# A change to a kernel

A Trainium2 kernel in Tile. Each change is traced through the code before it is run; then its result is given, and at the end why.

## The inputs

From the reference program:

~~~python
D_MODEL = 1024
BATCH = 1
SEQ = 512
DEPTH = 1
D_MIX = D_MODEL
HEAD_DIM = 64
ATTN_WIDTH = D_MIX // 2
CONV_WIDTH = D_MIX - ATTN_WIDTH
N_HEADS = ATTN_WIDTH // HEAD_DIM
N_KV_HEADS = 2
GQA_GROUP = N_HEADS // N_KV_HEADS
KV_WIDTH = N_KV_HEADS * HEAD_DIM
N_CONV_GROUPS = CONV_WIDTH // HEAD_DIM
WINDOW = 128
CONV_K = 3
IN_WIDTH = ATTN_WIDTH + 2 * KV_WIDTH + 3 * CONV_WIDTH
N_KEYS = 128
N_EXPERTS = N_KEYS * N_KEYS
PEER_HEADS = 8
PEER_TOPK = 16
D_KEY = 256
D_HALF = D_KEY // 2
PEER_CHUNK = 128
EPS = 1e-6
NEG = -1e30
DEPTH_2 = 2
N_MIXERS = 2
MLA_HEADS = 8
MLA_Q_LORA = 256
MLA_KV_LORA = 256
MLA_NOPE = 128
MLA_ROPE = 64
MLA_V = 128
ROPE_THETA = 10000.0
Q_BLOCK = 128
HGRN_HEADS = 8
HGRN_DK = D_MODEL // HGRN_HEADS
HGRN_DV = D_MODEL // HGRN_HEADS
HGRN_CHUNK = 64
D_FF = ((8 * D_MODEL // 3 + 255) // 256) * 256
D_PLE = 256
LN_EPS = 1e-5
RMS_EPS = 1e-6
DEEPNORM_ALPHA = (2 * DEPTH_2) ** 0.25
DEEPNORM_BETA = (8 * DEPTH_2) ** -0.25
_drawn_inputs = setup_inputs
def setup_inputs(seed=0):
    out = dict(first_inputs(seed))
    for name, value in second_inputs(seed + 1).items():
        if name != "x":
            out[name + "_2"] = value
    return out
def setup_inputs(seed=0):
    import zlib
    import numpy as np
    out = dict(_drawn_inputs(seed))
    spreads = {}
    factors = {'norm1_g': 3.454,
     'b_in': 3.007,
     'attn_sinks': 8.0,
     'attn_out_g': 5.021,
     'conv_out_g': 5.349,
     'b_out': 4.044,
     'norm2_g': 4.016,
     'final_g': 3.237,
     'mla_q_norm_2': 8.0,
     'mla_kv_norm_2': 8.0,
     'hgrn_lb_logits_2': 8.0,
     'hgrn_out_norm_2': 5.839}
    for name, (base, spread) in spreads.items():
        noise = np.random.default_rng([zlib.crc32(name.encode()), seed]).standard_normal(out[name].shape)
        drawn = base * np.exp(spread * noise) if base else spread * noise
        out[name] = __import__('jax').numpy.asarray(drawn.astype(out[name].dtype))
    for name, factor in factors.items():
        out[name] = (out[name] * factor).astype(out[name].dtype)
    return out
~~~

## The kernel

This version passes the check below. Parts that the changes do not touch are left out, as marked.

~~~python
import itertools
from contextlib import ExitStack
import numpy as np
import concourse.bass as bass
import concourse.tile as tile
from concourse import mybir
from concourse.masks import make_identity
F32 = mybir.dt.float32
F16 = mybir.dt.float16
F32R = mybir.dt.float32r
I32 = mybir.dt.int32
U32 = mybir.dt.uint32
# ... lines 13 to 17 left out
def _kn(w, ncol):
    K, N = w.shape
# ... lines 20 to 22 left out
def _kh(w, kk):
    K, N = w.shape
# ... lines 25 to 51 left out
def _layout(i):
# ... lines 53 to 90 left out
    ks = 512 + (np.arange(64) + 32) % 64
# ... lines 92 to 121 left out
    blk = np.zeros((128, 128), f)
# ... lines 123 to 133 left out
class _Kernel:
    def __init__(self, tc, a, dbg=None):
        self.tc, self.nc, self.a, self.dbg = tc, tc.nc, a, dbg or (lambda *x: None)
    def psum(self, na, nv, nt):
        self.banks.close()
        E = lambda n, b: self.banks.enter_context(self.tc.tile_pool(name=n, bufs=b, space=PSUM))
        self.psa, self.psv = E("psa", na), E("psv", nv)
        self.pst = E("pst", nt) if nt else None
    def col(self, name, j=0, n=1):
        o = _COLAT[name][0] + j
        return self.cols[:, o:o + n]
# ... lines 145 to 148 left out
    def brow(self, pool, name, tag="row", bufs=1):
        return self.bcast_row(pool, self.a["rows"][_ROWS.index(name)], 1024, "brow", tag, bufs)
    def split(self, full, h, l, eng="act", pool=False):
        nc = self.nc
        if eng == "act":
            nc.scalar.activation(h, full, AF.Copy)
        else:
            nc.vector.tensor_copy(h, full)
        (nc.gpsimd if pool else nc.vector).tensor_tensor(l, full, h.bitcast(F32), ALU.subtract)
    def wload(self, src, pool=False):
        n = src.shape[-1]
        raw = self.wpool.tile([128, n], F32, tag="raw", name="raw", bufs=4)
        self.nc.sync.dma_start(raw, src)
        wh = self.wpool.tile([128, n], F32R, tag="wh", name="wh", bufs=5)
        wl = self.wpool.tile([128, n], F32R, tag="wl", name="wl", bufs=5)
        self.split(raw, wh, wl, pool=pool)
        return wh, wl
    def mm3(self, out, A, B, first, last):
        nc = self.nc
# ... lines 168 to 181 stand in the diff
        n0 = 0
# ... lines 183 to 189 stand in the diff
                    if k == K - 1:
                        consume(n, pn)
                    yield
            n0 = ns[-1] + 1
    def gemm_tm_steps(self, xs, halves, consume, ramp=1, pool=0):
        K = len(xs)
        for n, chunks in enumerate(halves):
            ws = []
            for i, src in enumerate(chunks):
                wh, wl = self.wload(src, n == 0 and i < pool)
                wh = wh.rearrange("p (k n) -> p k n", n=512)
                wl = wl.rearrange("p (k n) -> p k n", n=512)
                ws += [(wh[:, k, :], wl[:, k, :]) for k in range(wh.shape[1])]
            t0 = 0
            while t0 < 4:
                ts = range(t0, min(4, t0 + (ramp if n == 0 and t0 == 0 else 1)))
                ps = [self.psv.tile([128, 512], F32, tag="v", name="psv") for _ in ts]
                for k in range(K):
                    for t, pt in zip(ts, ps):
                        s = slice(t * 128, t * 128 + 128)
                        self.mm3(pt, (xs[k][0][:, s], xs[k][1][:, s]), ws[k], k == 0, k == K - 1)
                        if k == K - 1:
                            consume(n, t, pt)
                        yield
                t0 = ts[-1] + 1
    def gemm_fm(self, *args, **kw):
        for _ in self.gemm_fm_steps(*args, **kw):
            pass
    def gemm_tm(self, *args, **kw):
        for _ in self.gemm_tm_steps(*args, **kw):
            pass
    def rstd(self, out, ss, scale, eps_tile):
        self.nc.scalar.activation(out, ss, AF.Sqrt, bias=eps_tile, scale=scale)
        self.nc.vector.reciprocal(out, out)
    def to_fm(self, xn, A, B, n=8, keep=None, ks=None):
        nc = self.nc
        xs = []
        for k in ks or range(n):
            pt = self.pst.tile([128, 512], F32, tag="t", name="pt")
            for t in range(4):
                nc.tensor.transpose(pt[:, t * 128:(t + 1) * 128], xn[t][:, k * 128:(k + 1) * 128],
                                    self.ident)
# ... lines 232 to 246 stand in the diff
                pt = self.pst.tile([128, 512], F32, tag="t", name="ptk")
# ... lines 248 to 254 stand in the diff
            j = self.work.tile([128, d], F32, tag="sq", name="sq", bufs=1)
            ss = self.small.tile([128, 1], F32, tag="ss", name="ss", bufs=4)
            nc.scalar.activation(j, x[t], AF.Square, accum_out=ss)
# ... lines 258 to 299 stand in the diff
        with tc.tile_pool(name="m0", bufs=1) as p:
            xt = []
            for t in range(4):
                x = self.res.tile([128, 1024], F32, tag="res", name="x", bufs=4)
                nc.sync.dma_start(x, a["x"][t * 128:(t + 1) * 128, :])
                xt.append(x)
            self.sc = self.const.tile([128, 8], F32, name="sc")
            nc.scalar.activation(self.sc, self.col("c", 0, 8), AF.Silu)
            swmask = p.tile([128, 256], F32, name="swmask")
            nc.sync.dma_start(swmask, a["k_swmask"])
            blk = p.tile([128, 128], F32, name="blk")
            nc.sync.dma_start(blk, a["k_blk64"])
# ... lines 312 to 338 stand in the diff
                    nc.scalar.activation(o, ps, AF.Identity, bias=b)
                    qk[n] = o
                elif n == 5:
                    o = p.tile([128, 512], F32, tag="cv0", name="vfm", bufs=2)
                    nc.scalar.activation(o, ps, AF.Identity, bias=b)
                    pt = self.pst.tile([128, 512], F32, tag="t", name="ptv")
                    for t in range(4):
                        nc.tensor.transpose(pt[:, t * 128:(t + 1) * 128], o[:, t * 128:(t + 1) * 128],
                                            self.ident)
                    nc.vector.tensor_copy(vt.rearrange("p a b -> p (a b)"), pt)
                    for blkn in range(4):
                        self.sw_block(p, blkn, qk, vt, swmask, sinks, oall)
                else:
                    j, g = divmod(n - 6, 3)
                    if g < 2:
                        o = p.tile([128, 512], F32, tag=f"cv{g}", name=f"cv{g}", bufs=2 - g)
# ... lines 355 to 377 stand in the diff
            mix = list(zip(mixh, mixl)) + self.sw_finish(p, oall)
            gate1 = ada["gate1"]
            bo = self.brow(p, "b_out", "b4", 4)
            nc.vector.tensor_tensor(bo, bo, gate1, ALU.mult)
            for t in range(4):
# ... lines 383 to 390 stand in the diff
                nc.vector.tensor_tensor(x1[t][:, s], x1[t][:, s], tmp, ALU.add)
            self.gemm_tm(mix,
                         [[a["w_out"][n, c] for c in range(4)] for n in range(2)], consume2, ramp=3)
            A2 = self.const.tile([128, 8], F32, name="A2")
            nc.vector.tensor_tensor(A2, ada["s2p"], self.col("norm2_g", 0, 8), ALU.mult)
# ... lines 396 to 398 left out
            self.xs2 = self.to_fm(self.rms_tokens(x1, p), A2, ada["B2"], keep=self.h2)
    def sw_block(self, p, n, qk, vt, swmask, sinks, oall):
        nc = self.nc
        W = 128 if n == 0 else 256
        lo = max(0, (n - 1) * 128)
        nb = W // 128
        po = self.psv.tile([128, 512], F32, tag="v", name="po")
        for g in range(2):
# ... lines 407 to 417 stand in the diff
            nm = self.small.tile([128, 4], F32, tag="nm4", name="nm4", bufs=2)
            nc.vector.tensor_scalar(nm, m, -1.0, None, ALU.mult)
            es = self.small.tile([128, 4], F32, tag="es4", name="es4", bufs=2)
            nc.vector.tensor_tensor(es, sk, m, ALU.subtract)
            nc.scalar.activation(es, es, AF.Exp)
            sm = self.small.tile([128, 4], F32, tag="sm4", name="sm4", bufs=2)
            for h in range(4):
                nc.scalar.activation(S[:, h, :W], S[:, h, :W], AF.Exp, bias=nm[:, h:h + 1],
# ... lines 426 to 440 stand in the diff
                sm[:, :, None].to_broadcast([128, 4, 64]), ALU.mult)
    def sw_finish(self, p, oall):
        nc = self.nc
        out = []
        ss = self.small.tile([128, 32], F32, name="ss32")
        for n in range(4):
            sq = p.tile([128, 1024], F32, tag="b4", name="osq", bufs=4)
            nc.scalar.activation(sq[:, 0:512], oall[:, n, :], AF.Square)
            nc.vector.tensor_reduce(ss[:, n * 8:(n + 1) * 8], sq[:, 0:512].rearrange("p (h d) -> p h d", d=64), AX.X, ALU.add)
        self.rstd(ss, ss, 1.0 / 64, self.eps6)
        o3 = oall.rearrange("p n (h d) -> p (n h) d", d=64)
        nc.vector.tensor_tensor(o3, o3, ss[:, :, None].to_broadcast([128, 32, 64]), ALU.mult)
        for j in range(4):
            pt = self.pst.tile([128, 512], F32, tag="t", name="pto")
            for n in range(4):
                nc.tensor.transpose(pt[:, n * 128:(n + 1) * 128], oall[:, n, j * 128:(j + 1) * 128], self.ident)
            g = self.col("attn_out_g", j)
            full = self.work.tile([128, 512], F32, tag="full", name="fullo", bufs=2)
            nc.vector.tensor_scalar(full, pt, g, None, ALU.mult)
            h = self.xpool.tile([128, 512], F32R, tag="xh", name="xh", bufs=8)
            l = self.xpool.tile([128, 512], F32R, tag="xl", name="xl", bufs=8)
            self.split(full, h, l)
            out.append((h, l))
        return out
    def expert_in(self, e2, pool=False):
        wh, wl = self.wload(self.a["peer_u"][e2], pool)
        ps = self.psa.tile([128, 512], F32, tag="a", name="psu")
        for k in range(8):
            s = slice(k * 128, k * 128 + 128)
            h, l = self.xs2[k]
            self.mm3(ps[:, :384], (wh[:, s], wl[:, s]), (h[:, 128:], l[:, 128:]), k == 0, k == 7)
        return ps[:, :384]
    def top16(self, v, i, s):
        nc = self.nc
        for r in range(2):
            e = slice(r * 8, r * 8 + 8)
            nc.vector.max(v[:, e], s)
            nc.vector.max_index(i[:, e], v[:, e], s)
            if r == 0:
                nc.vector.match_replace(s, v[:, e], s, -3.0e38)
    def peer_route(self, p, G, fill, step):
# ... lines 482 to 487 left out
        nc.vector.tensor_copy(iotae, iota[:, :, None].to_broadcast([128, 128, BT]))
        iotaj = p.tile([128, 16, 16], F16, name="iotaj")
        nc.vector.tensor_copy(iotaj, iota[:, 0:16, None].to_broadcast([128, 16, 16]))
# ... lines 491 to 497 stand in the diff
                nc.sync.dma_start(qT["k"].rearrange("p a b -> p (a b)"), a["keys"][:, n * 128:(n + 2) * 128])
            o = self.work.tile([128, 512], F32, tag="full", name="qT", bufs=2)
            nc.scalar.activation(o, ps, AF.Copy)
# ... lines 501 to 522 stand in the diff
            g = p.tile([128, 8, 16], F32, tag="g", name="g", bufs=2)
            nc.vector.tensor_tensor(g, sc, sc[:, :, 0:1].to_broadcast([128, 8, 16]), ALU.subtract)
            nc.scalar.activation(g, g, AF.Exp)
            sm = self.small.tile([128, 8], F32, tag="gs", name="gs", bufs=2)
# ... lines 527 to 539 stand in the diff
                for hh in range(2):
                    hs = slice(hh * 4, hh * 4 + 4)
                    ib = p.tile([128, 4, 16, 16], F16, tag="ib", name="ib", bufs=1)
                    nc.scalar.activation(ib, I[x][:, t, hs, :, None].to_broadcast([128, 4, 16, 16]), AF.Copy)
                    eq = p.tile([128, 4, 16, 16], F16, tag="eq", name="eq", bufs=1)
                    nc.vector.tensor_tensor(eq, iotaj[:, None].to_broadcast([128, 4, 16, 16]),
                                            af[:, hs, None, :].to_broadcast([128, 4, 16, 16]), ALU.is_equal)
                    nc.vector.tensor_tensor(eq, eq, ib, ALU.mult)
                    for w in (8, 4, 2):
                        nc.vector.tensor_tensor(eq[:, :, 0:w], eq[:, :, 0:w], eq[:, :, w:2 * w], ALU.add)
                    nc.vector.tensor_tensor(e[:, hs], eq[:, :, 0], eq[:, :, 1], ALU.add)
                    fill(2.2, 0.0)
                es.append(e.rearrange("p h k -> p (h k)"))
            fill(1.5, 0.3)
            if t == 0:
                ef = p.tile([128, 128], F32, tag="ef", name="ef", bufs=1)
                for dst, hi, lo in ((self.ui, es[0], es[1]), (self.vi, es[1], es[0])):
# ... lines 557 to 562 stand in the diff
                nc.tensor.transpose(pt[:, n * 128:(n + 1) * 128], src, self.ident)
            eT = p.tile([128, 4, 128], F16, tag="eT", name="eT", bufs=2)
            nc.vector.tensor_copy(eT[:, 0:2], pt[:, 0:256].rearrange("p (a b) -> p a b", a=2))
            g14 = p.tile([128, 128], F32, tag="g14", name="g14", bufs=1)
# ... lines 567 to 569 left out
            for c in range(4):
                gt = p.tile([128, 128, 32], F32, tag="gt", name="gt", bufs=2)
                for q in range(32 // BT):
                    t0 = c * 32 + q * BT
                    b = [eT[:, x, None, t0:t0 + BT].to_broadcast([128, 128, BT]) for x in range(4)]
# ... lines 575 to 579 left out
                    for r0 in range(0, BT, 4):
                        pg = self.psv.tile([128, 4, 128], F32, tag="v", name="pg")
                        for r in range(4):
                            nc.tensor.matmul(pg[:, r], o1[:, :, r0 + r], oh[:, :, r0 + r], start=True, stop=False)
                            nc.tensor.matmul(pg[:, r], o1[:, :, r0 + r], ol[:, :, r0 + r], start=False, stop=True)
                        o = q * BT + r0
# ... lines 586 to 592 stand in the diff
        au = p.tile([128, 128], F32, name="au")
        junk = p.tile([128, 1024], F16, name="junk")
        def row(table, idx, j):
            r = self.res.tile([128, 1024], F32, tag="res", name="row", bufs=4)
# ... lines 597 to 600 left out
        for j in range(128):
            r = row(a["peer_u_rows"], self.ui, j)
            nc.vector.scalar_tensor_tensor(junk, r, 1.0, self.h2, ALU.mult, ALU.mult, accum_out=au[:, j:j + 1])
            yield
        nc.scalar.activation(au, au, AF.Gelu)
        nc.vector.tensor_tensor(au, au, self.g0, ALU.mult)
        for j in range(128):
# ... lines 608 to 610 left out
            else:
                nc.vector.scalar_tensor_tensor(w, r, au[:, j:j + 1], w, ALU.mult, ALU.add)
            yield
    def peer(self):
        tc, nc, a = self.tc, self.nc, self.a
        NT = 384
        self.ui = self.keep.tile([128, 128], U32, name="ui")
        self.vi = self.keep.tile([128, 128], U32, name="vi")
        self.g0 = self.keep.tile([128, 128], F32, name="g0")
        with tc.tile_pool(name="peerd", bufs=1, space=DRAM) as pd, tc.tile_pool(name="p0", bufs=1) as p0:
# ... lines 621 to 624 left out
            AD = []
            y0 = self.work.tile([128, 1024], F32, tag="sq", name="y0", bufs=1)
            gat = self.gathered(p0, y0)
            given = [0]
            def step():
                if next(gat, self) is not self:
                    given[0] += 1
# ... lines 632 to 638 stand in the diff
                    spent[0] += 0.0
                    spent[1] += 3.95
                def fill(vector, tensor):
                    spent[0] += vector
                    spent[1] += tensor
                    while spent[1] < spent[0] and len(AD) < 128:
                        early()
                def rstep():
                    step()
                    fill(1.15, 0.0)
                self.peer_route(p, G, fill, rstep)
                while len(AD) % 8:
                    early()
            NE = len(AD)
            self.psum(2, 1, 0)
            with tc.tile_pool(name="p2", bufs=1) as p:
# ... lines 655 to 661 stand in the diff
                    due[0] += n
                    with tc.issue_after(mul.ins):
                        while due[0] >= 1.0:
                            step()
                            due[0] -= 1.0
                for gi, e0 in enumerate(groups):
                    if gi % 2 == 0:
                        g = p.tile([128, 12, 8, 32], F32, tag="g", name="g", bufs=2)
                        for c in range(12):
                            nc.sync.dma_start(g[:, c].rearrange("p e t -> p (e t)"),
                                              G[c][:, e0 * 32:(e0 + 8) * 32])
                    ws = []
                    for e in range(4):
                        e2 = e0 + e
                        ga = p.tile([128, NT], F32, tag="ga", name="ga", bufs=7)
                        if e2 < NE:
                            nc.sync.dma_start(ga, AD[e2])
                        else:
                            nc.scalar.activation(ga, self.expert_in(e2), AF.Gelu)
                        mul = nc.vector.tensor_tensor(
                            ga.rearrange("p (c t) -> p c t", t=32), ga.rearrange("p (c t) -> p c t", t=32), g[:, :, gi % 2 * 4 + e, :], ALU.mult)
                        h = p.tile([128, NT], F32R, tag="wgh", name="wgh", bufs=8)
# ... lines 684 to 693 left out
                    if gi == ng - 2:
# ... lines 695 to 697 left out
                        for t in range(4):
                            x1.append(self.res.tile([128, 1024], F32, tag="res", name="x1", bufs=4))
# ... lines 700 to 715 left out
                        tmp = self.work.tile([128, 512], F32, tag="full", name="tmp", bufs=2)
# ... lines 717 to 745 left out
    def proj_ln(self, p, ks, w, y):
        nc = self.nc
        z = [p.tile([128, 1024], F32, tag="b4", name="z", bufs=4) for _ in range(4)]
        def consume(n, t, ps):
            s = slice(n * 512, n * 512 + 512)
            nc.vector.scalar_tensor_tensor(z[t][:, s], y[t][:, s], _ALPHA, ps, ALU.mult, ALU.add)
        self.gemm_tm(ks, [[self.a[w][n, c] for c in range(4)] for n in range(2)], consume, ramp=3)
        return self.ln_tokens(z)
    def mla(self):
        tc, nc, a = self.tc, self.nc, self.a
        with tc.tile_pool(name="mla", bufs=1) as p:
            xn = self.rms_tokens(self.x1, p)
            xs = self.to_fm(xn, self.col("final_g", 0, 8), None)
# ... lines 759 to 768 left out
                    j = self.work.tile([128, 1024], F32, tag="sq", name="sq", bufs=1)
# ... lines 770 to 804 left out
            sc = float(np.float32(192.0 ** -0.5))
            for h in range(8):
                rb = (h % 2) * 64
                po = self.psv.tile([128, 512], F32, tag="v", name="po")
                for i in range(4):
                    W = (i + 1) * 128
# ... lines 811 to 819 left out
                    E = p.tile([128, 512], F32, tag="cn", name="E", bufs=4)
# ... lines 821 to 827 left out
                    et = p.tile([128, 512], F32, tag="rp0", name="et", bufs=2)
# ... lines 829 to 869 left out
    def ffn_ple(self, j, last):
        tc, nc, a = self.tc, self.nc, self.a
        with tc.tile_pool(name="ffn", bufs=1) as p:
            y, xs = self.y, self.xs
# ... lines 874 to 904 left out
            for k in range(2):
                raw = p.tile([128, 512], F32, tag="sg", name="pT", bufs=2)
# ... lines 907 to 932 left out
    def hgrn(self):
        tc, nc, a = self.tc, self.nc, self.a
        with tc.tile_pool(name="hg", bufs=1) as p:
# ... lines 936 to 955 left out
            xs = self.to_fm(y, None, None)
# ... lines 957 to 959 left out
            K, Q, F, gt = {}, {}, {}, {}
# ... lines 961 to 990 left out
            def finish(h0, h1):
                r = ss[:, :, h0:h1]
                self.rstd(r, r, 1.0 / 128, self.eps6)
                for t in range(4):
                    o3 = v[t][:, h0 * 128:h1 * 128].rearrange("p (h d) -> p h d", d=128)
                    nc.vector.tensor_tensor(o3, o3, ss[:, t, h0:h1, None].to_broadcast([128, h1 - h0, 128]), ALU.mult)
                    for n in range(2):
                        lo, hi = max(h0 * 128, n * 512), min(h1 * 128, n * 512 + 512)
# ... lines 999 to 1005 left out
            for i in range(4):
                count = (96, 48, 48, 32)[i]
                due = [0.0]
                def fill():
                    due[0] += count / 8 + 1e-6
                    while due[0] >= 1.0:
                        next(stream, None)
                        due[0] -= 1.0
# ... lines 1014 to 1021 left out
    def hgrn_pair(self, p, i, q, k, f, v, ss, masks, fill):
        nc = self.nc
        A = p.tile([128, 2, 512], F32, tag="A", name="A", bufs=2)
# ... lines 1025 to 1034 left out
        tot, at = flat(f), 0
        for li, m in enumerate(_LEVELS):
            nb = 512 // m
# ... lines 1038 to 1057 left out
        for h in range(2):
# ... lines 1059 to 1065 left out
            po = self.psv.tile([128, 512], F32, tag="v", name="pho")
            S = None
            for c in range(4):
# ... lines 1069 to 1072 left out
                if c < 3:
                    pn = self.pst.tile([128, 512], F32, tag="t", name="pS")
                    nc.tensor.matmul(pn[:, :128], kT[:, s], v[c][:, hs])
                    Sn = p.tile([128, 128], F32, tag="S", name="S", bufs=4)
# ... lines 1077 to 1081 left out
                    S = Sn
# ... lines 1083 to 1087 left out
    def run(self, stop=99):
        tc, nc, a = self.tc, self.nc, self.a
        with ExitStack() as st:
            E = st.enter_context
            self.const = E(tc.tile_pool(name="const", bufs=1))
            self.small = E(tc.tile_pool(name="small", bufs=2))
            self.work = E(tc.tile_pool(name="work", bufs=2))
            self.wpool = E(tc.tile_pool(name="wring", bufs=3))
            self.xpool = E(tc.tile_pool(name="xs", bufs=8))
            self.res = E(tc.tile_pool(name="res", bufs=4))
            front = E(ExitStack())
            self.keep = front.enter_context(tc.tile_pool(name="keep", bufs=1))
            self.banks = E(ExitStack())
            self.psum(3, 3, 2)
            self.ident = self.const.tile([128, 128], F32, name="ident")
            make_identity(nc, self.ident)
            self.ones = self.const.tile([128, 128], F32, name="ones")
# ... lines 1105 to 1134 left out
~~~

## The check

Each version is built for the chip and then run in the instruction-level simulator with its race detector on. The run must end, and the outputs must be finite and agree with the reference within bounds. A version can fail by a data race, a semaphore race, a deadlock, NaN or inf, wrong values, a read of memory that it has not written, or a refusal by the build. The simulator fills memory that was never written with NaN and refuses most reads of bytes that still belong to an earlier tile. Tile gives a tile its slot at its first write; tiles of one tag take their slots in the order in which the code first writes them, while other ready work may be reordered; a deadlock over slots is found when the kernel is built. The race detector takes semaphore waits and drains, with what follows from them, as order. Queue order serves between TensorE's matmuls and transposes, except in the row-tile case below; on another engine it does not order a compute instruction's write after an earlier compute instruction's read, whatever the distance. It also counts as data races, when nothing orders them, two engines on one PSUM bank and 32-partition quadrant, reads included; two matmuls from different row tiles of one tiling mode into one bank and quadrant; and two Pool instructions in which different Q7 cores both read or both write the same 16 partitions, the cores being counted from each operand's start partition. A wait on an engine's compute instruction covers its earlier compute instructions. Most reads of SBUF or PSUM bytes last written under another tensor's name are refused, padding included.

## Change 1, to the kernel above

~~~diff
--- before.py
+++ after.py
@@ -168,14 +168,14 @@
         nc.tensor.matmul(out, A[0], B[0], start=first, stop=False)
         nc.tensor.matmul(out, A[0], B[1], start=False, stop=False)
         nc.tensor.matmul(out, A[1], B[0], start=False, stop=last)
-    def gemm_fm_steps(self, xs, chunks, consume, ramp=1, pool=0):
+    def gemm_fm_steps(self, xs, chunks, consume, ramp=1, pool=0, ws=()):
         K = len(xs)
         nm = chunks[0].shape[-1] // (128 * K)
-        ws = {}
+        ws = dict(ws)
         def weights(n):
             if n // nm not in ws:
-                ws[n // nm] = [w.rearrange("p (k n) -> p k n", k=K) for w in self.wload(chunks[n // nm], n // nm < pool)]
-            wh, wl = ws[n // nm]
+                ws[n // nm] = self.wload(chunks[n // nm], n // nm < pool)
+            wh, wl = (w.rearrange("p (k n) -> p k n", k=K) for w in ws[n // nm])
             s = slice(n % nm * 128, n % nm * 128 + 128)
             return lambda k: (wh[:, k, s], wl[:, k, s])
         total = nm * len(chunks)
@@ -183,7 +183,8 @@
         while n0 < total:
             ns = range(n0, min(total, n0 + (ramp if n0 == 0 else 1)))
             w = [weights(n) for n in ns]
-            ps = [self.psa.tile([128, 512], F32, tag="a", name="psa") for _ in ns]
+            ps = [self.psa.tile([128, 512], F32, tag="a", name="psa") if i < 3 else
+                  self.psv.tile([128, 512], F32, tag="v", name="psa") for i in range(len(ns))]
             for k in range(K):
                 for n, wn, pn in zip(ns, w, ps):
                     self.mm3(pn, wn(k), xs[k], k == 0, k == K - 1)
@@ -232,15 +233,21 @@
             full = self.work.tile([128, 512], F32, tag="full", name="full", bufs=2)
             h = self.xpool.tile([128, 512], F32R, tag="xh", name="xh", bufs=8)
             l = self.xpool.tile([128, 512], F32R, tag="xl", name="xl", bufs=8)
-            if A is None:
-                nc.vector.tensor_copy(full, pt)
-                nc.scalar.activation(h, pt, AF.Copy)
-            elif B is None:
-                nc.vector.tensor_scalar(full, pt, A[:, k:k + 1], None, ALU.mult)
-                nc.scalar.activation(h, pt, AF.Copy, scale=A[:, k:k + 1])
-            else:
-                nc.vector.tensor_scalar(full, pt, A[:, k:k + 1], B[:, k:k + 1], ALU.mult, ALU.add)
-                nc.scalar.activation(h, pt, AF.Identity, bias=B[:, k:k + 1], scale=A[:, k:k + 1])
+            both = (nc.scalar, nc.vector) if k % 2 == 0 else (nc.scalar, nc.scalar)
+            for o, e in zip((h, full), both):
+                if e is nc.scalar:
+                    if A is None:
+                        e.activation(o, pt, AF.Copy)
+                    elif B is None:
+                        e.activation(o, pt, AF.Copy, scale=A[:, k:k + 1])
+                    else:
+                        e.activation(o, pt, AF.Identity, bias=B[:, k:k + 1], scale=A[:, k:k + 1])
+                elif A is None:
+                    e.tensor_copy(o, pt)
+                elif B is None:
+                    e.tensor_scalar(o, pt, A[:, k:k + 1], None, ALU.mult)
+                else:
+                    e.tensor_scalar(o, pt, A[:, k:k + 1], B[:, k:k + 1], ALU.mult, ALU.add)
             nc.vector.tensor_tensor(l, full, h.bitcast(F32), ALU.subtract)
             xs.append((h, l))
             if keep is not None:
@@ -248,7 +255,7 @@
                 nc.tensor.transpose(pt[:, 0:128], full[:, 0:128], self.ident)
                 nc.scalar.activation(keep[:, k * 128:(k + 1) * 128], pt[:, 0:128], AF.Copy)
         return xs
-    def rms_tokens(self, x, pool, d=1024, eps=None):
+    def rms_tokens(self, x, pool, d=1024, fast=True):
         nc = self.nc
         xn = []
         for t in range(4):
@@ -258,42 +265,53 @@
             r = self.small.tile([128, 1], F32, tag="r", name="r", bufs=4)
             self.rstd(r, ss, 1.0 / d, self.eps6)
             o = pool.tile([128, d], F32, tag="b4", name="xn", bufs=4)
-            nc.vector.tensor_scalar(o, x[t], r, None, ALU.mult)
+            if fast:
+                nc.vector.tensor_scalar(o, x[t], r, None, ALU.mult)
+            else:
+                nc.scalar.activation(o, x[t], AF.Copy, scale=r)
             xn.append(o)
         return xn
-    def ada_acc(self, s, pool, ring):
-        nc = self.nc
-        acc = pool.tile([128, 1024], F32, tag="acc", name="acc", bufs=1)
-        for k in range(8):
-            w = (ring or pool).tile([128, 1024], F32, tag="raw", name="rawa", bufs=4 if ring else 2)
-            nc.sync.dma_start(w, self.a["w_ada"][s, k])
-            if k == 0:
-                nc.vector.tensor_scalar(acc, w, self.sc[:, 0:1], None, ALU.mult)
-            else:
-                nc.vector.scalar_tensor_tensor(acc, w, self.sc[:, k:k + 1], acc, ALU.mult, ALU.add)
-            if k < 7:
+    def ada_acc(self, s, lo, w, pool, ring):
+        nc = self.nc
+        kk = 1024 // w if ring else 1
+        acc = pool.tile([128, w], F32, tag="et" if ring else "acc", name="acc", bufs=2)
+        for k0 in range(0, 8, kk):
+            t = (ring or pool).tile([128, kk, w], F32, tag="raw" if ring else "mix", name="rawa", bufs=4 if ring else 8)
+            nc.sync.dma_start(t, self.a["w_ada"][s, k0:k0 + kk, :, lo:lo + w].rearrange("k p n -> p k n"))
+            for k in range(kk):
+                c = self.sc[:, k0 + k:k0 + k + 1]
+                if k0 + k == 0:
+                    nc.vector.tensor_scalar(acc, t[:, k], c, None, ALU.mult)
+                else:
+                    nc.vector.scalar_tensor_tensor(acc, t[:, k], c, acc, ALU.mult, ALU.add)
+            if k0 + kk < 8:
                 yield
         self.acc = acc
-    def ada_col(self, s, bias, out, pool, plus=0.0, ring=None):
-        nc = self.nc
-        yield from self.ada_acc(s, pool, ring)
-        pt = self.pst.tile([128, 512], F32, tag="t", name="ptc")
-        for j in range(8):
-            nc.tensor.matmul(pt[:, j:j + 1], self.acc[:, j * 128:(j + 1) * 128], self.ones[:, 0:1])
-        nc.vector.scalar_tensor_tensor(out, pt[:, 0:8], plus, self.col(bias, 0, 8), ALU.add, ALU.add)
-        yield
-    def ada_row(self, s, brow, out, pool, ring=None):
-        nc = self.nc
-        yield from self.ada_acc(s, pool, ring)
+    def ada_col(self, s, bias, out, pool, plus=0.0, lo=0, hi=1024, w=512, ring=None):
+        nc = self.nc
+        for c0 in range(lo, hi, w):
+            yield from self.ada_acc(s, c0, w, pool, ring)
+            if not ring:
+                yield
+            pt = self.pst.tile([128, 512], F32, tag="t", name="ptc")
+            n, j0 = w // 128, c0 // 128
+            for j in range(n):
+                nc.tensor.matmul(pt[:, j:j + 1], self.acc[:, j * 128:(j + 1) * 128], self.ones[:, 0:1])
+            nc.vector.scalar_tensor_tensor(out[:, j0:j0 + n], pt[:, 0:n], plus, self.col(bias, j0, n), ALU.add, ALU.add)
+            yield
+    def ada_row(self, s, brow, out, pool):
+        nc = self.nc
         nc.sync.dma_start(out, bass.AP(tensor=self.a["rows"].tensor,
                                        offset=self.a["rows"][_ROWS.index(brow)].offset,
                                        ap=[[0, 128], [1, 1024]]))
-        for h in range(2):
+        for c0 in range(0, 1024, 512):
+            yield from self.ada_acc(s, c0, 512, pool, None)
+            yield
             pt = (self.pst or self.psa).tile([128, 512], F32, tag="t" if self.pst else "a", name="ptr")
-            nc.tensor.matmul(pt, self.ones, self.acc[:, h * 512:(h + 1) * 512])
-            c = slice(h * 512, h * 512 + 512)
+            nc.tensor.matmul(pt, self.ones, self.acc)
+            c = slice(c0, c0 + 512)
             nc.vector.tensor_tensor(out[:, c], pt, out[:, c], ALU.add)
-        yield
+            yield
     def mixer0(self):
         tc, nc, a = self.tc, self.nc, self.a
         self.h2 = self.keep.tile([128, 1024], F32, name="h2")
@@ -312,27 +330,28 @@
             sinks = self.bcast_row(p, a["sinks"], 8, "sinks")
             ada = {n: p.tile([128, 8], F32, name=n) for n in ("s1p", "B1", "s2p", "B2")}
             ada["gate1"] = p.tile([128, 1024], F32, name="gate1")
-            for _ in self.ada_col(1, "b_scale1", ada["s1p"], p, plus=1.0, ring=self.wpool):
-                pass
             A1 = self.const.tile([128, 8], F32, name="A1")
-            nc.vector.tensor_tensor(A1, ada["s1p"], self.col("norm1_g", 0, 8), ALU.mult)
-            B1 = ada["B1"]
-            for _ in self.ada_col(0, "b_shift1", B1, p, ring=self.wpool):
-                pass
+            xn = self.rms_tokens(xt, p, fast=False)
+            xs, ws = [], {}
+            for k in range(0, 8, 2):
+                c, r = slice(k, k + 2), dict(lo=k * 128, hi=k * 128 + 256, w=256, ring=self.wpool)
+                for _ in itertools.chain(self.ada_col(1, "b_scale1", ada["s1p"], p, plus=1.0, **r),
+                                         self.ada_col(0, "b_shift1", ada["B1"], p, **r)):
+                    pass
+                nc.vector.tensor_tensor(A1[:, c], ada["s1p"][:, c], self.col("norm1_g", k, 2), ALU.mult)
+                xs += self.to_fm(xn, A1, ada["B1"], ks=range(k, k + 2))
+                for n in range(len(ws), min(5, len(ws) + 2)):
+                    ws[n] = self.wload(a["w_in"][n], True)
             later = itertools.chain(self.ada_row(2, "gate1", ada["gate1"], p),
                                     self.ada_col(4, "b_scale2", ada["s2p"], p, plus=1.0),
                                     self.ada_col(3, "b_shift2", ada["B2"], p))
-            xs = self.to_fm(self.rms_tokens(xt, p), A1, B1)
             qk = {}
             conv_in = {}
             mixh, mixl = [], []
-            for j in range(4):
-                mixh.append(p.tile([128, 512], F32R, name=f"mixh{j}"))
-                mixl.append(p.tile([128, 512], F32R, name=f"mixl{j}"))
             vt = p.tile([128, 4, 128], F32, name="vt")
             def consume(n, ps):
                 b = self.col("b_in", n)
-                if n < 8:
+                for _ in range(5 if 2 <= n < 14 else 0):
                     next(later, None)
                 if n < 5:
                     o = p.tile([128, 512], F32, name=f"qk{n}")
@@ -355,23 +374,24 @@
                         nc.scalar.activation(o, ps, AF.Identity, bias=b)
                         conv_in[g] = o
                         return
-                    z = p.tile([128, 514], F32, tag="z", name="z", bufs=1)
+                    z = p.tile([128, 514], F32, tag="z", name="z", bufs=2)
                     nc.vector.memset(z[:, 0:2], 0.0)
                     nc.vector.scalar_tensor_tensor(z[:, 2:514], ps, b, conv_in[1], ALU.add, ALU.mult)
                     cw = [self.col("conv_w", i * 4 + j) for i in range(3)]
-                    o = p.tile([128, 512], F32, tag="cvo", name="cvo", bufs=1)
+                    o = p.tile([128, 512], F32, tag="cvo", name="cvo", bufs=2)
                     nc.vector.tensor_scalar(o, z[:, 0:512], cw[0], None, ALU.mult)
                     nc.vector.scalar_tensor_tensor(o, z[:, 1:513], cw[1], o, ALU.mult, ALU.add)
                     nc.vector.scalar_tensor_tensor(o, z[:, 2:514], cw[2], o, ALU.mult, ALU.add)
                     nc.vector.tensor_tensor(o, o, conv_in[0], ALU.mult)
-                    sq = p.tile([128, 512], F32, tag="cvs", name="cvs", bufs=1)
-                    nc.scalar.activation(sq, o, AF.Square)
+                    r = p.tile([128, 512], F32, tag="cvr", name="cvr", bufs=2)
+                    nc.scalar.activation(r, o, AF.Square)
                     pt = self.pst.tile([128, 512], F32, tag="t", name="ptms")
-                    nc.tensor.matmul(pt, blk, sq)
-                    r = p.tile([128, 512], F32, tag="cvr", name="cvr", bufs=1)
+                    nc.tensor.matmul(pt, blk, r)
                     nc.scalar.activation(r, pt, AF.Ln, bias=self.eps6, scale=1.0 / 64)
                     nc.scalar.activation(r, r, AF.Exp, scale=-0.5)
                     nc.vector.scalar_tensor_tensor(o, o, self.col("conv_out_g", j), r, ALU.mult, ALU.mult)
+                    mixh.append(p.tile([128, 512], F32R, tag="mix", name="mixh", bufs=8))
+                    mixl.append(p.tile([128, 512], F32R, tag="mix", name="mixl", bufs=8))
                     self.split(o, mixh[j], mixl[j])
             oall = p.tile([128, 4, 512], F32, name="oall")
             self.gemm_fm(xs, [a["w_in"][c] for c in range(18)], consume)
@@ -383,8 +403,6 @@
                 nc.gpsimd.tensor_tensor(xt[t], xt[t], bo, ALU.add)
             x1 = xt
             def consume2(n, t, ps):
-                for _ in range(3):
-                    next(later, None)
                 s = slice(n * 512, n * 512 + 512)
                 tmp = self.work.tile([128, 512], F32, tag="full", name="wo", bufs=2)
                 nc.vector.tensor_tensor(tmp, ps, gate1[:, s], ALU.mult)
@@ -407,11 +425,14 @@
             b = g * 64
             sk = sinks[:, g * 4:g * 4 + 4]
             S = p.tile([128, 4, 256], F32, tag="b4", name="S", bufs=4)
-            for h in range(4):
+            for h in range(0, 4, 2):
                 pt = self.pst.tile([128, 512], F32, tag="t", name="pts")
-                nc.tensor.matmul(pt[:, :W], qk[h][b:b + 64, n * 128:(n + 1) * 128], qk[4][b:b + 64, lo:lo + W])
-                nc.vector.scalar_tensor_tensor(S[:, h, :W], pt[:, :W], 0.125, swmask[:, 256 - W:],
-                                               ALU.mult, ALU.add)
+                for i in range(2):
+                    nc.tensor.matmul(pt[:, i * W:(i + 1) * W], qk[h + i][b:b + 64, n * 128:(n + 1) * 128],
+                                     qk[4][b:b + 64, lo:lo + W])
+                nc.vector.scalar_tensor_tensor(
+                    S[:, h:h + 2, :W], pt[:, :2 * W].rearrange("p (h w) -> p h w", h=2), 0.125,
+                    swmask[:, None, 256 - W:].to_broadcast([128, 2, W]), ALU.mult, ALU.add)
             m = self.small.tile([128, 4], F32, tag="m4", name="m4", bufs=2)
             nc.vector.tensor_reduce(m, S[:, :, :W], AX.X, ALU.max)
             nc.vector.tensor_tensor(m, m, sk, ALU.max)
@@ -426,15 +447,20 @@
                                      accum_out=sm[:, h:h + 1])
             nc.vector.tensor_tensor(sm, sm, es, ALU.add)
             nc.vector.reciprocal(sm, sm)
-            for h in range(4):
+            for h in range(0, 4, 2):
                 pt = self.pst.tile([128, 512], F32, tag="t", name="ptt")
-                for j in range(nb):
-                    nc.tensor.transpose(pt[:, j * 128:(j + 1) * 128], S[:, h, j * 128:(j + 1) * 128], self.ident)
-                et = p.tile([128, 256], F32, tag="et", name="et", bufs=2)
-                nc.scalar.activation(et[:, :W], pt[:, :W], AF.Copy)
-                for j in range(nb):
-                    nc.tensor.matmul(po[:, b * 4 + h * 64:b * 4 + (h + 1) * 64], et[:, j * 128:(j + 1) * 128],
-                                     vt[:, lo // 128 + j, b:b + 64], start=j == 0, stop=j == nb - 1)
+                for i in range(2):
+                    for j in range(nb):
+                        c = (i * nb + j) * 128
+                        nc.tensor.transpose(pt[:, c:c + 128], S[:, h + i, j * 128:(j + 1) * 128], self.ident)
+                et = p.tile([128, 512], F32, tag="et", name="et", bufs=2)
+                nc.scalar.activation(et[:, :2 * W], pt[:, :2 * W], AF.Copy)
+                for i in range(2):
+                    for j in range(nb):
+                        c = (i * nb + j) * 128
+                        o = b * 4 + (h + i) * 64
+                        nc.tensor.matmul(po[:, o:o + 64], et[:, c:c + 128], vt[:, lo // 128 + j, b:b + 64],
+                                         start=j == 0, stop=j == nb - 1)
             nc.vector.tensor_tensor(
                 oall[:, n, g * 256:(g + 1) * 256].rearrange("p (h d) -> p h d", d=64),
                 po[:, g * 256:(g + 1) * 256].rearrange("p (h d) -> p h d", d=64),
@@ -491,7 +517,7 @@
         I = [p.tile([128, 4, 8, 16], U32, name=f"i{h}") for h in range(2)]
         SC = p.tile([128, 4, 8, 16], F32, name="SC")
         CI = p.tile([128, 4, 8, 16], U32, name="CI")
-        qT = {}
+        qT, scores = {}, []
         def consume(n, ps):
             if n % 2 == 0:
                 qT["k"] = p.tile([128, 2, 128], F32, tag="keys", name="keys", bufs=2)
@@ -501,22 +527,26 @@
             pt = self.pst.tile([128, 512], F32, tag="t", name="ptsc")
             for t in range(4):
                 nc.tensor.matmul(pt[:, t * 128:(t + 1) * 128], o[:, t * 128:(t + 1) * 128], qT["k"][:, n % 2, :])
-            sc = p.tile([128, 4, 128], F32, tag="sc", name="sc", bufs=4)
+            if n % 8 == 0:
+                scores.append(p.tile([128, 8, 4, 128], F32, tag="gt", name="sc", bufs=2))
+            sc = scores[-1][:, n % 8]
             nc.scalar.activation(sc.rearrange("p a b -> p (a b)"), pt, AF.Copy)
-            qT[n] = sc
             fill(1.2, 6.2)
             if n % 2 == 0:
                 return
-            h = n // 2
-            for t in range(4):
-                V = [self.small.tile([128, 16], F32, tag=f"v{x}", name=f"v{x}", bufs=2) for x in range(2)]
-                for x in range(2):
-                    self.top16(V[x], I[x][:, t, h, :], qT[n - 1 + x][:, t, :])
-                cand = p.tile([128, 16, 16], F32, tag="cand", name="cand", bufs=2)
-                nc.vector.tensor_tensor(cand, V[0][:, :, None].to_broadcast([128, 16, 16]),
-                                        V[1][:, None, :].to_broadcast([128, 16, 16]), ALU.add)
-                self.top16(SC[:, t, h, :], CI[:, t, h, :], cand.rearrange("p a b -> p (a b)"))
-                fill(4.0, 0.0)
+            for t in range(2):
+                topk(t, n // 2)
+        def topk(t, h):
+            V = [self.small.tile([128, 16], F32, tag=f"v{x}", name=f"v{x}", bufs=2) for x in range(2)]
+            for x in range(2):
+                self.top16(V[x], I[x][:, t, h, :], scores[h // 4][:, h % 4 * 2 + x, t, :])
+            cand = p.tile([128, 80], F32, tag="cand", name="cand", bufs=2)
+            for i0, ni, nj, at in ((0, 2, 16, 0), (2, 2, 8, 32), (4, 4, 4, 48), (8, 8, 2, 64)):
+                nc.vector.tensor_tensor(cand[:, at:at + ni * nj].rearrange("p (i j) -> p i j", j=nj),
+                                        V[0][:, i0:i0 + ni, None].to_broadcast([128, ni, nj]),
+                                        V[1][:, None, 0:nj].to_broadcast([128, ni, nj]), ALU.add)
+            self.top16(SC[:, t, h, :], CI[:, t, h, :], cand)
+            fill(3.0, 0.0)
         self.gemm_fm(self.xs2, [a["w_query"][c] for c in range(16)], consume)
         for t in range(4):
             sc = SC[:, t]
@@ -527,13 +557,19 @@
             nc.vector.tensor_reduce(sm, g, AX.X, ALU.add)
             nc.vector.reciprocal(sm, sm)
             nc.vector.tensor_tensor(g, g, sm[:, :, None].to_broadcast([128, 8, 16]), ALU.mult)
+            U = lambda n: p.tile([128, 8, 16], U32, tag=n, name=n, bufs=1)
+            cc, sh, ii, jj = U("cc"), U("sh"), U("ii"), U("jj")
+            nc.vector.tensor_scalar(cc, CI[:, t], 15, 16, ALU.bitwise_and, ALU.bitwise_or)
+            nc.vector.tensor_scalar(sh, CI[:, t], 4, None, ALU.logical_shift_right)
+            nc.vector.tensor_scalar(sh, sh, -1, 5, ALU.mult, ALU.add)
+            nc.vector.tensor_tensor(ii, cc, sh, ALU.logical_shift_right)
+            nc.vector.tensor_tensor(jj, ii, sh, ALU.logical_shift_left)
+            nc.vector.tensor_tensor(jj, jj, cc, ALU.bitwise_xor)
+            nc.vector.tensor_scalar(jj, jj, 15, None, ALU.bitwise_and)
+            ij = (ii, jj)
             es = []
             for x in range(2):
-                ai = p.tile([128, 8, 16], U32, tag="ai", name="ai", bufs=1)
-                if x == 0:
-                    nc.vector.tensor_scalar(ai, CI[:, t], 4, None, ALU.logical_shift_right)
-                else:
-                    nc.vector.tensor_scalar(ai, CI[:, t], 15, None, ALU.bitwise_and)
+                ai = ij[x]
                 af = p.tile([128, 8, 16], F16, tag="af", name="af", bufs=2)
                 nc.vector.tensor_copy(af, ai)
                 e = p.tile([128, 8, 16], F32, tag=f"e{x}", name=f"e{x}", bufs=2)
@@ -557,6 +593,11 @@
                     nc.vector.scalar_tensor_tensor(ef, hi, 128.0, lo, ALU.mult, ALU.add)
                     nc.vector.tensor_copy(dst, ef)
                 nc.vector.tensor_copy(self.g0, g.rearrange("p h k -> p (h k)"))
+                for tt in range(2, 4):
+                    for h in range(8):
+                        topk(tt, h)
+                        for _ in range(2):
+                            step()
                 continue
             pt = self.pst.tile([128, 512], F32, tag="t", name="ptr")
             for n, src in enumerate((es[0], es[1], g.rearrange("p h k -> p (h k)"))):
@@ -586,7 +627,8 @@
                         nc.scalar.activation(gt[:, :, o:o + 4].rearrange("p e t -> p t e"), pg, AF.Copy,
                                              scale=1.0 / 16384.0)
                     fill(2.5, 0.9)
-                    step()
+                    if q % 4 == 0:
+                        step()
                 nc.sync.dma_start(G[t * 4 - 4 + c], gt.rearrange("p e t -> p (e t)"))
     def gathered(self, p, w):
         nc, a = self.nc, self.a
@@ -632,7 +674,7 @@
             with tc.tile_pool(name="p1", bufs=1) as p:
                 spent = [0.0, 0.0]
                 def early():
-                    ga = p.tile([128, NT], F32, tag="ga", name="ga", bufs=2)
+                    ga = p.tile([128, NT], F32, tag="ga", name="ga", bufs=4)
                     nc.scalar.activation(ga, self.expert_in(len(AD), True), AF.Gelu)
                     AD.append(pd.tile([128, NT], F32, name=f"AD{len(AD)}"))
                     nc.sync.dma_start(AD[-1], ga)
@@ -655,7 +697,7 @@
                 out = [[self.psv.tile([128, 512], F32, name=f"y{t}{n}") for n in range(2)] for t in range(3)]
                 groups = list(range(NE, 128, 4)) + list(range(0, NE, 4))
                 ng = len(groups)
-                cost = [3.6 if e0 >= NE else 1.0 for e0 in groups]
+                cost = [16 if e0 >= NE else 1.0 for e0 in groups]
                 rate = (256 - given[0]) / (sum(cost[:ng - 3]))
                 due = [0.0]
                 def spread(n):
~~~

### Trace

1. Hunks in the diff's order:
- `gemm_fm_steps`: takes `ws=()`, stores raw `(wh, wl)` pairs and rearranges at use. A ramp beyond 3 takes `psv` banks.
- `to_fm`: picks the engine for `h` and `full` by the parity of k.
- `rms_tokens`: `eps` becomes `fast`; the slow form is a ScalarE Copy with `scale=r`.
- `ada_acc`/`ada_col`/`ada_row`: work in widths of 256 or 512, with tags `et`, `acc`, `raw`, `mix`; `ada_row` loses `ring`.
- `mixer0`: computes A1/B1 in pairs of columns, preloads five weights, changes the pace of `later`, and puts `mixh`/`mixl` on tag `mix` (8 slots). `z`, `cvo`, `cvr` get 2 buffers and `cvs` goes.
- `sw_block`: two heads share one PSUM tile; `et` is 512 wide.
- `peer_route`: scores go in tag `gt`, candidates shrink to 80, indices are decoded anew, and t = 2, 3 are deferred.
- `step` every fourth q; `ga` 4 buffers in `p1`; cost 16 in `peer`.

2. `gemm_fm_steps`. `dict(())` is empty. Each `weights(n)` call has its own `wh`, `wl`, `s` for its lambda, so a ramp cannot mix them. Is the preload used? The call remains `self.gemm_fm(xs, [a["w_in"][c] for c in range(18)], consume)`, without `ws`, so chunks 0 to 4 are loaded a second time. The preloaded tiles are accessed only inside `split`. Five fit `bufs=5`, and each slot is freed after the Pool subtract. Wasted work, same values.

3. `to_fm`. k = 0: ScalarE writes `h`, VectorE writes `full`, from one `pt`. k = 1: ScalarE writes both. Could the two engines collide on the bank? Tile serializes two engines on one bank of a tensor. The operands are PSUM in and SBUF out with `[128,1]` scalars, legal on both engines. The subtract reads `full` and `h` after their writes. The four calls with `ks=range(k, k + 2)` append 0..7 in order, and `xh`/`xl` hold 8.

4. A1/B1. For k = 2: lo = 256, hi = 512, w = 256, kk = 4. `ada_acc` runs k0 = 0 and 4, loading `[128,4,256]`, 4 KiB, the size of the `raw` tiles. `c` indexes `sc` at 0..7, and only 0 initialises `acc`. `ada_col` then has n = 2, j0 = 2: two one-column matmuls on acc columns 0:128 and 128:256 into `pt[:, 0:2]`, written to `out[:, 2:4]`. The second matmul clears written-bits, not data, and nothing accumulates across the two. A1 columns 2:4 are formed before `to_fm` reads them, so no unwritten column is read. `xn` holds all four `b4` slots until the last transpose, and the next `b4` user comes later in the code.

5. Does `later` finish, and does `mix` deadlock? Each 512 half yields 7 times in `ada_acc`, once after it and once after its result: 9. Three generators of two halves give 54 yields. `range(5 if 2 <= n < 14 else 0)` gives 60 calls; the chain is exhausted on call 55, at n = 12. `mixh`/`mixl` are first written at n = 8, 11, 14 and 17. Between n = 8 and n = 12 at most four slots are held, leaving at least four for `rawa`, each freed by its VectorE read. Slots come from a free pool, so a held `mixh` blocks no rotation. At n = 14 and 17 only mix tiles remain, and 4 + 4 fill 8 exactly. `gate1`, `s2p` and `B2` are complete before `bo` and `A2` read them, so dropping the calls in `consume2` loses nothing.

6. `self.acc` is shared, but the chain is sequential and the ring calls end before it starts. `acc` with a ring uses `et`: 2 slots, 256 wide against 512, both declaring `bufs=2`. In the printed part of p the `raw` pair (8 KiB) goes, `et` adds 2 KiB, and z/cvo/cvr less cvs add about 4 KiB; the total falls.

7. Convolution. `r` is Square's output, then the matmul's moving operand, then Ln's output. The write after the TensorE read is a tracked dependency, and Ln also reads that matmul's `pt`. `mixh.append` happens just before `mixh[j]`, with j = 0..3 in order.

8. `sw_block`. n = 0: W = 128, pts columns 0:256. n = 1: W = 256, columns 0:512, exactly one 2 KiB bank. Do two row tiles write one bank? Within a pts tile both matmuls use the same b, hence the same row group; g = 1 uses new tiles. VectorE reads one PSUM tensor and an SBUF mask. Transposes with nb = 2 go to c = 0, 128, 256, 384. For h = 2, i = 1, b = 64 the output column is 256 + 192 = 448, up to 512. Each accumulation group in `po` ends before the next begins, so its `start` clears no open sum.

9. Scores. h = 5, x = 1 is n = 11: `scores[1]`, index 11 % 8 = 3, and `h % 4 * 2 + x` = 3. Both `gt` slots hold scores until the `topk(tt, h)` loop inside t == 0. The first `gt` proper is written at t = 1, after that loop in the code. Does anything in that loop need a `gt`? It reads scores and calls `fill` and `step`; the printed `early` and row reads use other tags. No cycle. One score tile is 8·4·128·4 = 16 KiB, equal to `gt`.

10. Are `ui`, `vi`, `g0` written before the new steps? All three are written before the `tt` loop. SC and CI for t = 1 come from `range(2)` in `consume`, and for t = 2, 3 from the loop before `continue`.

11. Candidates. With sorted lists only pairs with (i+1)(j+1) ≤ 16 can matter. i = 1 needs j ≤ 7, i = 2 j ≤ 4, i = 4 j ≤ 2, i = 7 j ≤ 1, i = 8 j = 0; all are kept. The four blocks fill 0:32, 32:48, 48:64, 64:80, all 80 columns, so `max` reads nothing unwritten.

12. Decode. Code 5: cc = 21, sh = 5, ii = 0, jj = 21 & 15 = 5. Code 20: cc = 20, sh = 4, ii = 1, jj = 4. Code 45: cc = 29, sh = 3, ii = 3, jj = 29 ^ 24 = 5; the block gives 2 + 13//8 = 3 and 5. Code 79: cc = 31, sh = 1, ii = 15, jj = 1. `-1` and `5` under mult/add give 1..5, exact in the fp32 ALU that the Trainium skill's VectorE page describes; shifts and xor act on raw bits of U32 tiles. Mult is not combined with a bit operation in any one instruction. How the builder encodes integer immediates for mult is not printed.

13. Space in p1: `sc` frees 8 KiB, `cand` about 1.4 KiB; `ga` adds 3 KiB and the four U tiles less `ai` 1.5 KiB. It shrinks.

14. Pacing. `given` counts 32 new steps plus those at q % 4 == 0, and `rate` is computed from `256 - given[0]`. Cost 16 reshapes the sum and its shares together. Extra steps on an exhausted generator return `self` harmlessly. The lines calling `spread`, and any other `ada_row` caller, are left out; no verdict rests on them.

15. Weighing: no printed fault was found. The riskiest new accesses are scores sharing `gt`, closed by `topk(tt, h)` standing before `continue`, and `mix`, closed by `2 <= n < 14` exhausting the chain at n = 12. What remains is unseen callers and integer immediates. The forecast is a pass, with redundant loads.

Verdict before the run: it passes the check (chance of passing: 80 in 100).

### Result

The version passed the check.

## Why change 1 passed

A near version read memory that it had not written, or went out of bounds:

~~~text
RuntimeError: Attempt to read data for sbuf tensor B2_121 (id: 23) accessed memory that's uninitialized
~~~

From that version to this one (the hunks that bear on the fault; 11 others are left out):

~~~diff
--- before.py
+++ after.py
@@ -283,4 +292,6 @@
         for c0 in range(lo, hi, w):
             yield from self.ada_acc(s, c0, w, pool, ring)
+            if not ring:
+                yield
             pt = self.pst.tile([128, 512], F32, tag="t", name="ptc")
             n, j0 = w // 128, c0 // 128
@@ -296,4 +307,5 @@
         for c0 in range(0, 1024, 512):
             yield from self.ada_acc(s, c0, 512, pool, None)
+            yield
             pt = (self.pst or self.psa).tile([128, 512], F32, tag="t" if self.pst else "a", name="ptr")
             nc.tensor.matmul(pt, self.ones, self.acc)
@@ -337,11 +349,8 @@
             conv_in = {}
             mixh, mixl = [], []
-            for j in range(4):
-                mixh.append(p.tile([128, 512], F32R, name=f"mixh{j}"))
-                mixl.append(p.tile([128, 512], F32R, name=f"mixl{j}"))
             vt = p.tile([128, 4, 128], F32, name="vt")
             def consume(n, ps):
                 b = self.col("b_in", n)
-                if n < 8:
+                for _ in range(5 if 2 <= n < 14 else 0):
                     next(later, None)
                 if n < 5:
@@ -393,6 +404,4 @@
             x1 = xt
             def consume2(n, t, ps):
-                for _ in range(4):
-                    next(later, None)
                 s = slice(n * 512, n * 512 + 512)
                 tmp = self.work.tile([128, 512], F32, tag="full", name="wo", bufs=2)
~~~

The place where it could most easily have broken is the pace of `later`, the generator that fills `gate1`, `s2p` and `B2` while `consume` runs. Each 512-wide half yields 7 times in `ada_acc`, once after it and once after its result: 9 per half, 54 over three generators. `for _ in range(5 if 2 <= n < 14 else 0)` gives 60 calls, so the last piece of `B2` is issued by call 54, at n = 12, before `bo`, `A2` or `to_fm` reads any of the three.

The near version had no extra `yield`: 8 per half, 48 in all. It made 8 calls under `if n < 8` and 4 in each of the 8 `consume2` calls, 40 together. Call 40 ends after the first half of `B2`, so `B2[:, 4:8]` is never written and `to_fm` reads it through `B[:, k:k + 1]`. The message names `B2_121` as uninitialized, which fits. By the same count, `bo` there multiplied by a `gate1` whose second half held only its bias (likely wrong values; the run stopped at the `B2` read, before its outputs were compared).

The deciding rule, that uninitialized memory may not be read, is the check's, shown by the message; the counts come from the code.

On a chip. No chip run of this version is shown, and a pass in the simulator leaves that open.

The trace in hindsight. Step 5 decided it: 54 yields against 60 calls, exhausted on call 55 at n = 12. It also observed that "dropping the calls in `consume2` loses nothing", which is the point where the near version fell short. The recounts hold: 60 calls, 8 `mix` slots, 80 candidates, the decoded codes 5, 20, 45 and 79, and 32 new `step` calls. The pass settles the doubts left open in steps 12 and 14 for the simulator only: the integer immediates of `-1` and `5`, and the left-out lines that call `spread`. Step 6's total covers printed tiles only, and the build accepted it.

To carry over. When generator work is spread over callbacks and its tile widths or yields change, count all yields against all `next` calls, and check that the last write comes before the first read of each result.
